# A change to a kernel

A Trainium2 kernel in raw Bass. Each change is traced through the code before it is run; then its result is given, and at the end why.

## The inputs

From the reference program:

~~~python
D_MODEL = 2048
BATCH = 1
SEQ = 256
DEPTH = 2
GRID_W = 64
CTX_LEN = 256
EPS = 1e-6
NA_HEADS = 16
NA_HEAD_DIM = 128
NA_WIDTH = NA_HEADS * NA_HEAD_DIM
NA_KH = 8
NA_KW = 16
SSD_HEAD_DIM = 64
SSD_WIDTH = D_MODEL
SSD_HEADS = SSD_WIDTH // SSD_HEAD_DIM
SSD_GROUPS = 8
SSD_HPG = SSD_HEADS // SSD_GROUPS
SSD_STATE = 128
SSD_CONV = 5
SSD_CHUNK = 128
SSD_XBC = SSD_WIDTH + 2 * SSD_GROUPS * SSD_STATE
SC_WIDTH = D_MODEL
SC_CONV = 3
MIX_WIDTH = NA_WIDTH + SSD_WIDTH
COL_Q = 0
COL_GATE_A = COL_Q + NA_WIDTH
COL_Z = COL_GATE_A + NA_WIDTH
COL_K = COL_Z + SSD_WIDTH
COL_V = COL_K + NA_WIDTH
COL_XBC = COL_V + NA_WIDTH
COL_DT = COL_XBC + SSD_XBC
EVEN_IN = COL_DT + 2 * SSD_HEADS
ODD_IN = 4 * SC_WIDTH
N_EVEN = (DEPTH + 1) // 2
N_ODD = DEPTH // 2
DEPTH_2 = 1
CHUNK = 64
Q_BLOCK = 128
HEAD_DIM = 128
D_MIX = D_MODEL
D_SB = D_MIX // 2
D_CH = D_MIX - D_SB
N_HEADS_SB = D_SB // HEAD_DIM
N_HEADS_CH = D_CH // HEAD_DIM
LEFT_CHUNKS = 8
BAND = LEFT_CHUNKS + 1
REL_CLIP = 256
def setup_inputs(seed=0):
    out = dict(first_inputs(seed))
    for name, value in second_inputs(seed + 1).items():
        if name != "x":
            out[name + "_2"] = value
    return out
def setup_inputs(seed=0):
    import zlib
    import numpy as np
    out = dict(_drawn_inputs(seed))
    spreads = {}
    factors = {'ctx': 2.874,
     'ssd_conv_b': 7.522,
     'ssd_d': 7.229,
     'ssd_norm_g': 4.451,
     'q_norm_g': 8.0,
     'k_norm_g': 8.0,
     'na_rpb': 8.0,
     'norm_g_2': 6.776,
     'q_norm_g_2': 8.0,
     'k_norm_g_2': 8.0,
     'rel_bias_2': 8.0}
    for name, (base, spread) in spreads.items():
        noise = np.random.default_rng([zlib.crc32(name.encode()), seed]).standard_normal(out[name].shape)
        drawn = base * np.exp(spread * noise) if base else spread * noise
        out[name] = jnp.asarray(drawn.astype(out[name].dtype))
    for name, factor in factors.items():
        out[name] = (out[name] * factor).astype(out[name].dtype)
    return out
~~~

## The kernel

This version passes the check below. Parts that the changes do not touch are left out, as marked.

~~~python
from contextlib import ExitStack
import concourse.bass as bass
import numpy as np
from concourse import mybir
F32 = mybir.dt.float32
ALU = mybir.AluOpType
ACT = mybir.ActivationFunctionType
AX = mybir.AxisListType
ds = bass.ds
P = 128
D = 2048
DC = D // P
T = 256
# ... lines 14 to 46 left out
N_CONSTS = _at
# ... lines 48 to 83 left out
def program(nc, ctx, ins, out, scratch, x_scratch, y_scratch, f_scratch, z_scratch):
    def sb(name, *shape):
        return ctx.enter_context(nc.sbuf_tensor(name, [P, *shape], F32))
    def sem(name):
        return ctx.enter_context(nc.semaphore(name))
    w = [sb(f"w{s}", DC, TILE) for s in range(SLOTS)]
    cst = sb("cst", N_CONSTS)
# ... lines 91 to 115 left out
    bank = [ctx.enter_context(nc.psum_tensor(f"bank{i}", [P, 512], F32)) for i in range(6)]
    wide = ctx.enter_context(nc.psum_tensor("wide", [P, 1024], F32))
    def const(name):
        a, n = CONSTS[name]
        return cst[:, a:a + n]
# ... lines 121 to 123 left out
    IDENT, ANTI, ONES, BIG_GE = const("ident"), const("anti"), const("ones"), const("big_ge")
# ... lines 125 to 201 left out
    q2raw, k2raw, q2, k2, znegs = (L(2, T) for _ in range(5))
# ... lines 203 to 207 left out
    zabs, zlog, stay, prob2 = (L(3 * P) for _ in range(4))
# ... lines 209 to 237 left out
    b, g, before = 0, 0, None
    for ph in PHASES:
        BANKS[ph[0]], GROUPS[ph[0]], EARLIER[ph[0]] = b, g, before
        b, g, before = b + ph[1] * ph[2], g + ph[1], ph
    PHASE = {ph[0]: ph for ph in PHASES}
# ... lines 243 to 286 left out
    def banks_of(phase, s):
        if early_phase(phase):
            return ((bank[0], bank[1]), (bank[3], bank[4]))[s % 2]
        return ((bank[0], bank[1]), (bank[2], wide[:, 512:1024]))[(s + (phase == "out2")) % 2]
    def emptied(phase, i, s):
        return BANKS[phase] + i * PHASE[phase][2] + 2 * s + (2 if phase != "out2" else -2)
    def squares_bank(i):
        return wide[:, 0:512] if is_first(i) else bank[4][:, :]
# ... lines 295 to 307 left out
    ada_used, ada_row = sem("ada_used"), sem("ada_row")
# ... lines 309 to 313 left out
    cols_pe, cols_dve, c_exp, c_silu, mod_ready = (
        sem(n) for n in ("cols_pe", "cols_dve", "c_exp", "c_silu", "mod_ready"))
# ... lines 316 to 319 left out
    def names(prefix, *which):
        return [sem(f"{prefix}_{n}") for n in which]
# ... lines 322 to 325 left out
    (s_conv, s_exp, s_silu, s_pads, s_xt, s_xtk, s_xe, s_cb, s_st, s_h, s_dd, s_ed, s_wm, s_yi, s_ys, s_t1, s_yz,
     s_rz, s_yn, s_ft, s_y) = names("ssd", "conv", "exp", "silu", "pads", "xt", "xtk", "xe", "cb", "st", "h", "dd",
# ... lines 328 to 345 left out
    def _(gp):
# ... lines 347 to 370 left out
    def _(sp):
# ... lines 372 to 396 left out
                    sp.dma_start(xrow[:, 2 + tb, :], ins["ctx"][0][tb * P:(tb + 1) * P, :]).then_inc(ctx_in, 16)
        sp.wait_ge(ada_used, 5)
        b, q = EARLY_PE[7]
        sp.dma_start(early(1)[:, 0:2, :], early_columns(b, q, (0, 1))).then_inc(early_half[1], 16)
        sp.dma_start(early(1)[:, 2:4, :], early_columns(b, q, (2, 3))).then_inc(w_loaded[1], 16)
        def slot_free(phase, i, s):
            if isinstance(i, int) and i == 0:
                prev = EARLIER[phase]
                if phase == "ssd":
                    return sp.wait_ge(acc_full, na_filled((39, 37, 38)[s]))
                name, n, per, used = prev
                if phase == "sco":
                    return wide_free(14 + s // 2)
                return sp.wait_ge(acc_full, BANKS[name] + (n - 1) * per + used[s])
            _, _, per, used = PHASE[phase]
            sp.wait_ge(acc_full, BANKS[phase] + (i - 1) * per + used[s])
        def wide_free(d):
            sp.wait_ge(acc_full, BANKS["sc"] + 4 * d + 2)
            sp.wait_ge(t_made, TILES["sc"] + d + 1)
        def na_biases(a):
            at = a * (2 * 465) if isinstance(a, int) else sp.snap(a * (2 * 465))
            wait(sp, na_max, 4 * a)
            for h in range(2):
                for half in range(2):
                    src = bass.AP(ins["na_rpb"].tensor, at + h * 465 + (5 - (1 - half)) * 31 - 48,
                                  [[1, NA_COLS], [31, 6], [1, NA_COLS]])
                    sp.dma_start(hankel[half * 64:half * 64 + 64, h, :, :], src).then_inc(na_hk_in, 16)
        for n in (0, 2, 1, *range(3, 40)):
            if n < 3:
                sp.wait_ge(ada_used, (4, 8, 6)[n])
            else:
                sp.wait_ge(acc_full, na_filled(n - 3))
            at = (COL_Q, COL_GATE, COL_K, COL_V, COL_Z)[n % 5] + (n // 5) * TILE
            if n == 0:
                sp.dma_start(w[0][:, 0:EIGHT, :], w_in[:, 0:EIGHT, at:at + TILE]).then_inc(early_half[0], 16)
                sp.dma_start(w[0][:, EIGHT:DC, :], w_in[:, EIGHT:DC, at:at + TILE]).then_inc(w_loaded[0], 16)
            else:
                load(na_slot(n), w_in[:, :, at:at + TILE])
            if n == 2:
                sp.wait_ge(xt_act, EIGHT)
                sp.dma_start(x_scratch, xT[:, :, :].rearrange("p a b -> p (a b)")).then_inc(x_moved, 16)
            if n % 5 == 1 and n > 5:
                na_biases(n // 5 - 1)
        na_biases(7)
        def ssd(i):
            at = columns(i, COL_X)
            half = [COL_B + i * P, COL_C + i * P] if isinstance(i, int) else [
                sp.snap(i * P + COL_B), sp.snap(i * P + COL_C)]
            if is_first(i):
                sp.wait_ge(acc_full, na_filled(38))
                load(2, w_in[:, :, ds(at, TILE)])
            else:
                slot_free("ssd", i, 0)
                load(0, w_in[:, :, ds(at, TILE)])
            if isinstance(i, int) and i == 1:
                load(2, w_out[0][:, :, TILE:2 * TILE])
            slot_free("ssd", i, 1)
            for n in range(2):
                sp.dma_start(w[1][:, :, n * P:(n + 1) * P], w_in[:, :, ds(half[n], P)]).then_inc(w_loaded[1], 16)
        iterations(sp, 8, ssd)
        def out_proj(i):
# ... lines 458 to 464 stand in the diff
                    sp.wait_ge(y_saved, 16 * 8)
                    sp.dma_start(yT[:, 0:DC, :].rearrange("p a b -> p (a b)"), y_scratch).then_inc(y_back, 16)
                if not (is_first(i) and s == 2):
                    load(s, w_out[s % 2][:, :, ds(at[s // 2], TILE)])
                if is_first(i) and s == 0:
                    sp.wait_ge(f_saved, 16 * 6)
                    sp.dma_start(yT[:, DC:DC + 12, :].rearrange("p a b -> p (a b)"), f_scratch[:, 0:12 * T]).then_inc(f_back, 16)
                if is_first(i) and s == 1:
                    sp.dma_start(xT[:, :, :].rearrange("p a b -> p (a b)"), x_scratch).then_inc(x_moved, 16)
                if is_first(i) and s == 2:
                    sp.wait_ge(f_saved, 16 * 7)
                    sp.dma_start(yT[:, DC + 12:DC + 14, :].rearrange("p a b -> p (a b)"),
                                 f_scratch[:, 12 * T:14 * T]).then_inc(f_back, 16)
        iterations(sp, 4, out_proj)
        def four(phase, src, starts, step, n, peeled=2):
            def body(i):
                at = [c + i * step if isinstance(i, int) else sp.snap(i * step + c) for c in starts]
                for s in range(SLOTS):
                    slot_free(phase, i, s)
                    load(s, src[:, :, ds(at[s], TILE)])
                    if phase == "out2" and s == 1 and is_first(i):
                        ch_biases(3)
            iterations(sp, n, body, peeled)
        def ch_biases(a):
            at = a * (2 * RELN) if isinstance(a, int) else sp.snap(a * (2 * RELN))
            sp.wait_ge(ch_mask, 1)
            wait(sp, ch_max, 4 * a)
            for h in range(2):
                for half, n in ((0, T), (1, T - 64)):
                    src = bass.AP(ins["rel_rev"].tensor, at + h * RELN + 1 + half * 64, [[1, 64], [1, n]])
                    sp.dma_start(hank2[half * 64:half * 64 + 64, h, 0:n], src).then_inc(ch_hk_in, 16)
        for d in range(16):
            at = (3, 1, 2, 0)[d % 4] * D + (d // 4) * 2 * TILE
            for n in range(2):
                s = 2 * (d % 2) + n
                if d < 2:
                    slot_free("sc", 0, s)
                elif n == 0:
                    wide_free(d - 2)
                load(s, w_sc[:, :, at + n * TILE:at + (n + 1) * TILE])
        four("sco", w_sco, [n * TILE for n in range(4)], 4 * TILE, 2)
        four("sb", w_in2, [n * 1024 for n in (0, 1, 3, 2)], TILE, 4)
        def ch(i):
            at = [4096 + n * 1024 + i * TILE if isinstance(i, int) else sp.snap(i * TILE + (4096 + n * 1024))
                  for n in (0, 1, 3, 2)]
            for s in range(SLOTS):
                slot_free("ch", i, s)
                load(s, w_in2[:, :, ds(at[s], TILE)])
                if s == 1 and not is_first(i):
                    ch_biases(i - 1)
        iterations(sp, 4, ch)
        four("out2", w_out2, [n * TILE for n in range(4)], 4 * TILE, 2)
    @block.tensor
    def _(pe):
        def mm(dst, lhsT, rhs, start=True, stop=True, free=False):
            return nc.tensor.matmul(dst, lhsT, rhs, start=start, stop=stop, skip_group_check=free)
        def tr(dst, src, n=P):
            return nc.tensor.transpose(dst, src, IDENT[0:n, 0:n])
        def loaded(s, phase, i):
            pe.wait_ge(w_loaded[s], loads(s, phase, i))
        def accumulate(phase, n, i):
            k = BANKS[phase] + i * PHASE[phase][2] + n
            wait(pe, acc_free, k - 1)
            return bank[n % 2]
        def featured(dst, s, ch, width, ready=None, chunks=range(DC)):
            for kc in chunks:
                if ready:
                    pe.wait_ge(norm_out, ready(kc))
                last = mm(dst, w[s][:, kc, ch * P:(ch + 1) * P], hT[:, kc, 0:width], kc == 0, kc == DC - 1)
            return last
        def tokened(dst, s, tb, width=TILE, weights=None):
            src = w[s] if weights is None else weights
            for kc in range(DC):
                last = mm(dst, hT[:, kc, tb * P:(tb + 1) * P], src[:, kc, 0:width], kc == 0, kc == DC - 1)
            return last
        pe.wait_ge(c_in, 48)
        tr(bank[2][:, 0:32], crow[0:32, :], 32).then_inc(cols_pe, 1)
        def rows_turned(k):
            pe.wait_ge((x_in, ctx_in)[k], 32)
            for m in range(EIGHT):
                n = EIGHT * k + m
                wait(pe, xt_act, n - 1)
                for c in range(2):
                    for tb in range(2):
# ... lines 549 to 554 stand in the diff
        def norm_halves(n, last):
            pe.wait_ge(norm_sum, n + 1)
            mm(bank[2][:, 0:T], ONES, ssq[:, 0:T], True, False)
            mm(bank[2][:, 0:T], ONES, ssq[:, T:2 * T], False, False)
            pe.wait_ge(norm_sq, 2 + 9 * n)
            mm(bank[2][:, 0:T], ONES, last, False, True).then_inc(norm_mm, 1)
        pe.wait_ge(c_silu, 1)
        pair = sil.rearrange("p (a b) -> p b a", a=2)
        def early_place(b, ch):
            at = (b % 2) * 16 + ch * 2
            return bank[0 if b < 2 else 3][:, at:at + 2]
        def early_tile(t):
            b, q = EARLY_PE[t]
            s = EARLY_SLOT[t]
            if t == 6:
                pe.wait_ge(w_loaded[s], 16)
            else:
                pe.wait_ge(early_half[s], 16 * (1 + EARLY_SLOT[:t].count(s)))
            tile = w[s][:, :, :].rearrange("p a b -> p (a b)").rearrange("p (a b) -> p a b", a=4)
            for kc in range(4):
                if kc == 2 and t != 6:
                    pe.wait_ge(w_loaded[s], 16 * (1 + EARLY_SLOT[:t].count(s)))
                for half in range(2):
                    last = mm(wide[0:2, half * 512:(half + 1) * 512], pair[:, 4 * q + kc, :],
                              tile[:, kc, half * 512:(half + 1) * 512], t in (0, 4) and kc == 0, t in (3, 7) and kc == 3)
            last.then_inc(ada_used, 1)
        def early_turn(n, b):
            pe.wait_ge(ada_row, 2 * n + 2)
            for ch in range(8):
                row = arow[n % 2][:, ch // 2, (ch % 2) * P:(ch % 2 + 1) * P]
                last = tr(early_place(b, ch), row, 2)
            return last
        def early_sums(b, k):
            for ch in range(8):
                last = tr(EARLY_BANKS[k][ch // 4][:, (ch % 4) * P:(ch % 4 + 1) * P], eaccs[b][:, k, ch * P:(ch + 1) * P])
            return last
        rows_turned(0)
        early_tile(0)
        early_tile(1)
        early_tile(2)
        rows_turned(1)
        pe.wait_ge(params_in, 16 * 19)
        for n in range(4):
            last = tr(bank[2][:, n * P:(n + 1) * P], prm[:, n, :])
        last.then_inc(cols_pe, 1)
        early_tile(3)
        early_turn(0, 0)
        early_tile(4)
        pe.wait_ge(early_taken, 4)
        pe.wait_ge(xt_act, DC)
# ... lines 605 to 619 stand in the diff
            for qb in range(2):
                mm(bank[3 + qb][:, :], qhat[:, h, qb * P:(qb + 1) * P], khat[:, h, :]).then_inc(na_sc, 1)
        def na_transposes(a, h):
            pe.wait_ge(na_pn, 4 * a + 2 * h + 2)
            wait(pe, na_pts, 2 * a + h)
            for kb in range(4):
                for qb in range(2):
                    last = tr(wide[:, kb * T + qb * P:kb * T + (qb + 1) * P], prob[:, qb, kb * P:(kb + 1) * P])
            last.then_inc(na_pt, 1)
        def na_values(a, h):
            pe.wait_ge(na_pts, 2 * a + h + 1)
            pe.wait_ge(n_made, 7 * a + 6)
            wait(pe, na_y, 2 * a + h)
            for kb in range(4):
                last = mm(bank[5][:, 0:T], vtok[:, kb, h * P:(h + 1) * P], probT[:, kb, :], kb == 0, kb == 3)
            last.then_inc(na_po, 1)
        def late_folded(a):
            pe.wait_ge(late_added, a + 1)
            mm(bank[3][:, 0:32], FOLD, late_rows).then_inc(late_sum, 1)
        def product(dst, weights, tokens, ready=None, turned=False, chunks=range(EIGHT)):
            for kc in chunks:
                if ready:
                    pe.wait_ge(ready[0], ready[1] + kc + 1)
                a, b = weights[:, kc, :], tokens[:, kc, :]
                last = mm(dst, b if turned else a, a if turned else b, kc == 0, kc == EIGHT - 1)
            return last
        def na_unit(i, u, midway=None):
            j = (0, 1, 2, 2, 3, 3, 4)[u]
            n, k = 5 * i + j, 14 * i + 2 * u
            s, turned = na_slot(n), j > 2
            x, sums = (HC, C_SUM) if u in (3, 5) else (H, X_SUM)
            if n > 0:
                pe.wait_ge(w_loaded[s], 16 * (EARLY[s] + n // 3 + 1))
            a = lambda m: bank[0][:, m * P:(m + 1) * P]
            b = lambda m: bank[1][:, m * P:(m + 1) * P]
            wait(pe, acc_free, k - 1)
            if n == 0:
                pe.wait_ge(early_half[0], 48)
                featured(bank[0][:, 0:T], s, 0, T, lambda kc: kc + 1, range(EIGHT))
                pe.wait_ge(w_loaded[0], 16 * (EARLY[0] + 1))
                featured(bank[0][:, 0:T], s, 0, T, lambda kc: kc + 1, range(EIGHT, DC)).then_inc(acc_full, 1)
                featured(bank[1][:, 0:T], s, 1, T).then_inc(acc_full, 1)
                return
            if i == 0 and u == 3:
                pe.wait_ge(norm_out, 2 * DC)
            product(a(0), quarter(s, 0, 0), x(0, 0), None, turned)
            product(a(1), quarter(s, 1, 0), x(0, 1), None, turned)
            t1, t2, t4 = na_places(n)
            if i == 0:
                pe.wait_ge(s_made, 4 if u < 3 else 8)
            pe.wait_ge(na_t, 3 * n - 2)
            product(a(2), t1, sums[1], None, turned)
            pe.wait_ge(na_t, 3 * n - 1)
            product(a(3), t2, sums[2], None, turned).then_inc(acc_full, 1)
            if midway:
                midway()
            pe.wait_ge(acc_free, k)
            product(b(0), quarter(s, 0, 1), sums[3], None, turned)
            product(b(1), quarter(s, 1, 1), sums[4], None, turned)
            pe.wait_ge(na_t, 3 * n)
            product(b(2), t4, x(1, 1), None, turned).then_inc(acc_full, 1)
        def na_sums(i, n, sq):
            pe.wait_ge(na_sqd, 3 * i + n + 1)
            wait(pe, na_lnfree, 3 * i + n)
            mm(bank[2][:, :], ONES, sq).then_inc(na_ss, 1)
        def na(i):
            first = is_first(i)
            a = i - 1
            na_unit(i, 0)
            if not first:
                na_scores(a, 0)
            na_unit(i, 1)
            if not first:
                na_transposes(a, 0)
                na_scores(a, 1)
            na_sums(i, 0, qsq)
            na_unit(i, 2)
            if not first:
                na_values(a, 0)
                na_transposes(a, 1)
            na_unit(i, 3)
            if not first:
                na_values(a, 1)
                late_folded(a)
            na_unit(i, 4)
            if not first:
                pe.wait_ge(mod_ready, i + 1)
            na_sums(i, 1, ksq[:, 0, :])
            na_unit(i, 5, lambda: na_sums(i, 2, ksq[:, 1, :]))
            na_unit(i, 6)
        for i in range(8):
# ... lines 711 to 722 stand in the diff
            mm(o[:, 0:32], LE, fwd(0))
            mm(o[:, 64:96], LE, fwd(1), True, False)
            mm(o[:, 64:96], ONES, fwd(0), False, True)
            mm(o[:, 96:128], GE, bwd(1))
            mm(o[:, 32:64], GE, bwd(0), True, False)
            mm(o[:, 32:64], ONES, bwd(1), False, True)
            mm(o[:, 192:224], GT, fwd(3))
            mm(o[:, 128:160], GT, fwd(2), True, False)
            mm(o[:, 128:160], ONES, fwd(3), False, True)
            mm(o[:, 160:192], LT, bwd(2))
            mm(o[:, 224:256], LT, bwd(3), True, False)
            mm(o[:, 224:256], ONES, bwd(2), False, True).then_inc(d_cs, 1)
        def rows_of_dt():
            pe.wait_ge(d_csout, 3)
            for tb in range(2):
                last = tr(bank[4][0:NDT, tb * P:(tb + 1) * P], cs[:, tb, :])
            last.then_inc(d_rows, 1)
        def ssd_turned(s):
            pe.wait_ge(s_silu, 4 * s + 3)
            wait(pe, s_t1, 2 * s)
            for tb in range(4):
                for c in range(2):
                    tr(wide[:, tb * TILE + c * P:tb * TILE + (c + 1) * P], xc[:, c, tb * P:(tb + 1) * P])
            for jb in range(2):
                last = tr(bank[5][:, jb * P:(jb + 1) * P], bT[:, T + jb * P:T + (jb + 1) * P])
            last.then_inc(s_xt, 1)
        def ssd_pairs(s):
            pe.wait_ge(s_silu, 4 * s + 4)
            for jb in range(2):
                last = mm(bank[2][:, jb * T:(jb + 1) * T], bT[:, jb * P:(jb + 1) * P], cmT[:, :])
            last.then_inc(s_cb, 1)
        def ssd_x(g, part):
            dst = accumulate("ssd", part, g)
            t1, t2, t4 = (x_places[:, m, :, :] for m in range(3))
            a, b = dst[:, 0:T], dst[:, T:2 * T]
            if part == 0:
                pe.wait_ge(s_made, 12)
                product(a, quarter(0, 0, 1), XC(0, 0))
                ssd_turned(g - 1)
                last = product(b, quarter(0, 1, 1), XC(0, 1))
            elif part == 1:
                pe.wait_ge(x_t, 3 * g - 1)
                product(a, t2, XC_SUM[2])
                ssd_pairs(g - 1)
                last = product(b, quarter(0, 0, 0), XC_SUM[3])
            elif part == 2:
                product(a, t1, XC_SUM[1])
                ssd_within(g - 1, 1)
                last = product(b, quarter(0, 1, 0), XC_SUM[4])
            else:
                pe.wait_ge(x_t, 3 * g)
                last = product(a, t4, XC(1, 1))
            last.then_inc(acc_full, 1)
        def ssd(g):
            first = is_first(g)
            s = g - 1
            loaded(2 if first else 0, "ssd", g)
            if first:
                dst = accumulate("ssd", 0, g)
                featured(dst[:, :], 2, 0, T + TC, None, range(EIGHT))
                na_scores(7, 0)
# ... lines 784 to 794 left out
            else:
# ... lines 796 to 799 left out
                wait(pe, s_y, 2 * s)
# ... lines 801 to 816 left out
            featured(dst[:, 0:T], 1, 1, T).then_inc(acc_full, 1)
            if first:
                rows_of_dt()
            if not first:
                ssd_features(s)
        def out_half(cb, ch, half, chunks=range(DC)):
            dst = bank[cb][:, ch * T:(ch + 1) * T]
            for kc in chunks:
                last = mm(dst, w[2 * cb + half][:, kc, ch * P:(ch + 1) * P], yT[:, half * DC + kc, :],
                          half + ch + kc == 0, half + ch == 2 and kc == DC - 1, True)
            return last
        def out_first(cb, ch, chunks=range(DC)):
            if ch == 0:
                loaded(2 * cb, "out", 0)
                pe.wait_ge(acc_free, BANKS["out"] + cb - 1)
            out_half(cb, ch, 0, chunks)
        def ssd_across(s):
            pe.wait_ge(s_h, s + 1)
            pe.wait_ge(s_xtk, s + 1)
            for ib, dst in enumerate((bank[5][:, :], wide[:, 0:512])):
                last = mm(dst, cmT[:, ib * P:(ib + 1) * P], hst)
            last.then_inc(s_ys, 1)
        def ssd_within(s, r):
            if r == 0:
                pe.wait_ge(s_xtk, s + 1)
                wait(pe, s_yz, 1 * s)
            pe.wait_ge(s_wm, 4 * s + r + 1)
            for ib in range(2):
                o = ib * TILE + r * 64
                for jb in range(2):
                    last = mm(bank[4][:, o:o + 64], wm[:, r % 2, jb * T + ib * P:jb * T + (ib + 1) * P],
                              xtk[:, jb, r * 64:(r + 1) * 64], jb == 0, jb == 1)
            last.then_inc(s_yi, 1)
        def ssd_features(s):
            pe.wait_ge(s_yn, 2 * s + 2)
            for c in range(2):
                for ib in range(2):
                    last = tr(bank[3][:, c * T + ib * P:c * T + (ib + 1) * P], yz[:, ib, c * P:(c + 1) * P])
            last.then_inc(s_ft, 1)
        iterations(pe, 8, ssd)
        pe.wait_ge(y_back, 16)
        out_first(1, 0)
        ssd_turned(7)
        ssd_pairs(7)
        out_first(1, 1, range(EIGHT))
        pe.wait_ge(s_xtk, 8)
        pe.wait_ge(s_xe, 8)
        pe.wait_ge(s_y, 14)
        for d in range(2):
            for jb in range(2):
                last = mm(bank[3][:, d * TILE:(d + 1) * TILE], btk[:, jb, :], xe[:, d, jb, :], jb == 0, jb == 1)
        last.then_inc(s_st, 1)
        out_first(1, 1, range(EIGHT, DC))
        ssd_within(7, 0)
        out_first(0, 0)
        ssd_within(7, 1)
        out_first(0, 1)
        ssd_within(7, 2)
        ssd_across(7)
        ssd_within(7, 3)
        loaded(1, "out", 0)
# ... lines 878 to 889 stand in the diff
                for kc in range(EIGHT):
                    last = mm(dst, weights[:, kc, :], tokens[:, kc, :], clears and half + kc == 0, half == 1 and kc == EIGHT - 1, True)
                return last
            s = 2 * (tile % 2) + half
            pair = (bank[3], bank[4]) if tile % 2 == 0 else (bank[0], bank[1])
            loaded(s, "out", tile // 2)
            x, sums, (t1, t2, t4) = OUT_IN[half], OUT_SUM[half], [(sums_x, sums_y)[half][:, m, :, :] for m in range(3)]
            a = lambda m: pair[0][:, m * P:(m + 1) * P]
            b = lambda m: pair[1][:, m * P:(m + 1) * P]
            if half == 0 and tile > 2:
                pe.wait_ge(acc_free, BANKS["out"] + 2 * tile - 2)
            add(a(0), quarter(s, 0, 0), x(0, 0), True)
            add(a(1), quarter(s, 1, 0), x(0, 1), False)
            pe.wait_ge(s_made, 16 + 4 * half)
            pe.wait_ge(o_t, 2 * tile + half - 3)
            add(a(3), quarter(s, 0, 1), sums[3], False)
            last = add(a(2), t2, sums[2], False)
            if half == 1:
                last.then_inc(acc_full, 1)
            add(b(0), t1, sums[1], True)
            add(b(1), quarter(s, 1, 1), sums[4], False)
            last = add(b(2), t4, x(1, 1), False)
            last.then_inc(acc_full if half == 1 else o_half, 1)
        for tile in range(2, 7):
            for half in range(2):
                out_products(tile, half)
        for half in range(2):
            loaded(2 + half, "out", 3)
        pe.wait_ge(acc_free, BANKS["out"] + 12)
        for ch in range(2):
            for k in range(2 * DC):
# ... lines 921 to 927 stand in the diff
                if 4 * i + s == 3:
                    pe.wait_ge(o_made, 2)
                return
            for g in (2 * s, 2 * s + 1):
                pe.wait_ge(acc_free, BANKS[phase] + i * PHASE[phase][2] + g - (1 if phase == "sc" and is_first(i) and g < 2 else 3))
        def seven(phase, s, i, x, sums, rows=None, made=None, turned=False, midway=None, rest=None):
            loaded(s, phase, i)
            banks_free(phase, s, i)
            pair = banks_of(phase, s)
            a = lambda n: pair[0][:, n * P:(n + 1) * P]
            b = lambda n: pair[1][:, n * P:(n + 1) * P]
            t = sums_of(phase, s)
            if rest is None:
                product(a(0), quarter(s, 0, 0), x(0, 0), rows, turned)
            product(a(1), quarter(s, 1, 0), x(0, 1), rows and (rows[0], rows[1] + EIGHT), turned, rest or range(EIGHT))
            pe.wait_ge(t_made, TILES[phase] + 4 * i + s + 1)
            if made is None:
                product(a(3), quarter(s, 0, 1), sums[3], None, turned)
                product(a(2), t[:, 1, :, :], sums[2], None, turned).then_inc(acc_full, 1)
                if midway:
                    midway()
                product(b(0), t[:, 0, :, :], sums[1], None, turned)
                product(b(1), quarter(s, 1, 1), sums[4], None, turned)
                product(b(2), t[:, 2, :, :], x(1, 1), None, turned).then_inc(acc_full, 1)
            else:
                product(b(2), t[:, 2, :, :], x(1, 1))
                summed(phase, s, sums, made)
        def summed(phase, s, sums, made):
            pair, t = banks_of(phase, s), sums_of(phase, s)
            a = lambda n: pair[0][:, n * P:(n + 1) * P]
            b = lambda n: pair[1][:, n * P:(n + 1) * P]
            pe.wait_ge(s_made, made + 1)
            product(a(3), quarter(s, 0, 1), sums[3])
            pe.wait_ge(s_made, made + 2)
            product(b(0), t[:, 0, :, :], sums[1])
            pe.wait_ge(s_made, made + 3)
            product(a(2), t[:, 1, :, :], sums[2]).then_inc(acc_full, 1)
            pe.wait_ge(s_made, made + 4)
            product(b(1), quarter(s, 1, 1), sums[4]).then_inc(acc_full, 1)
        def sc_double(d, midway=None):
            k, s = BANKS["sc"] + 4 * d, 2 * (d % 2)
            lo, hi = slice(0, TILE), slice(TILE, 2 * TILE)
            a, b, c, e = WIDE_BANKS
            q = lambda n, m: wide_quarter(d, n, m)
            t1, t2, t4 = (sums_wide[:, m, :, :] for m in range(3))
            freed = lambda n: pe.wait_ge(acc_free, k + n - 3 if d > 0 else k)
            rows = (norm_out, 2 * DC) if d == 0 else None
            loaded(s, "sc", d // 2)
            freed(0)
            product(a[:, lo], q(0, 0), H(0, 0), rows, True)
            product(a[:, hi], q(1, 0), H(0, 1), rows and (rows[0], rows[1] + EIGHT), True).then_inc(acc_full, 1)
            loaded(s + 1, "sc", d // 2)
            if d == 0:
                pe.wait_ge(t_made, 1)
                product(e[:, lo], t4, H(1, 1), None, True)
                pe.wait_ge(s_made, 21)
                product(b[:, hi], q(0, 1), H_SUM[3], None, True)
                pe.wait_ge(s_made, 22)
                product(c[:, lo], t1, H_SUM[1], None, True)
                pe.wait_ge(s_made, 23)
                product(c[:, hi], t2, H_SUM[2], None, True)
                pe.wait_ge(s_made, 24)
                product(b[:, lo], q(1, 1), H_SUM[4], None, True).then_inc(acc_full, 3)
                return
            freed(1)
            product(b[:, lo], q(1, 1), H_SUM[4], None, True)
            pe.wait_ge(t_half, d + 1)
            product(b[:, hi], q(0, 1), H_SUM[3], None, True).then_inc(acc_full, 1)
            if midway:
                midway()
            freed(2)
            product(c[:, lo], t1, H_SUM[1], None, True)
            pe.wait_ge(t_made, TILES["sc"] + d + 1)
            product(c[:, hi], t2, H_SUM[2], None, True).then_inc(acc_full, 1)
            freed(3)
            product(e[:, lo], t4, H(1, 1), None, True).then_inc(acc_full, 1)
        def rows_to_columns(made, j, free, rows):
            pe.wait_ge(made, j + 1)
            wait(pe, free[0], free[1])
            for f in range(4):
                for tb in range(2):
                    last = tr(wide[:, f * T + tb * P:f * T + (tb + 1) * P], rows[:, tb, f * P:(f + 1) * P])
            return last
        def u_columns(j):
            rows_to_columns(u_made, j, (sc_y, 4 * j), c_rows).then_inc(u_turned, 1)
        def gb_columns(j):
            rows_to_columns(gb_made, j, (u_in, j + 1), h_rows).then_inc(gb_turned, 1)
        for d in range(16):
            j, m = d // 4, d % 4
            if m == 3:
                sc_double(d, lambda: u_columns(j))
            elif m == 0 and j > 0:
                sc_double(d, lambda: gb_columns(j - 1))
            else:
                sc_double(d)
        begun, ended = range(4), range(4, EIGHT)
        pe.wait_ge(sc_y, 12)
        def first_quarters(s):
            loaded(s, "sco", 0)
            banks_free("sco", s, 0)
            product(banks_of("sco", s)[0][:, 0:P], quarter(s, 0, 0), Y(0, 0))
            product(banks_of("sco", s)[0][:, P:2 * P], quarter(s, 1, 0), Y(0, 1), None, False, begun)
        def last_quarter(chunks):
            product(banks_of("sco", 0)[1][:, 2 * P:3 * P], sums_of("sco", 0)[:, 2, :, :], Y(1, 1), None, False, chunks)
        first_quarters(0)
        first_quarters(1)
        gb_columns(3)
        pe.wait_ge(t_made, TILES["sco"] + 1)
        last_quarter(begun)
        pe.wait_ge(sc_y, 16)
        product(banks_of("sco", 0)[0][:, P:2 * P], quarter(0, 1, 0), Y(0, 1), None, False, ended)
        last_quarter(ended)
        summed("sco", 0, Y_SUM, 28)
        seven("sco", 1, 0, Y, Y_SUM, rest=ended)
        for t in range(2, 7):
            seven("sco", t % 4, t // 4, Y, Y_SUM)
        loaded(3, "sco", 1)
        banks_free("sco", 3, 1)
        for ch, dst in enumerate(banks_of("sco", 3)):
            for kc in range(DC):
# ... lines 1048 to 1053 stand in the diff
            mm(bank[3][:, 0:T], k2[:, h, 0:P], q2[:, h, :])
            mm(bank[3][:, T:T + P], k2[:, h, P:T], q2[:, h, P:T]).then_inc(sb_z, 1)
        def sb_weights(a, h):
            pe.wait_ge(sb_stay, 2 * a + h + 1)
            wait(pe, sb_p, 2 * a + h)
            o = bank[4]
            mm(o[:, 0:3 * P], GE, stay, True, False, True)
            mm(o[:, P:T], ONES, stay[:, T:T + P], False, True, True).then_inc(sb_w, 1)
        def values2(phase, a, h, p_ready, src, po, y):
            pe.wait_ge(p_ready, 2 * a + h + 1)
            pe.wait_ge(c_made, TILES[phase] + 4 * a + 4)
            wait(pe, y, 2 * a + h)
            o = bank[5][:, 0:T]
            mm(o, v2[:, 0, h * P:(h + 1) * P], src[:, 0:T], True, False)
            mm(o[:, P:T], v2[:, 1, h * P:(h + 1) * P], src[:, T:T + P], False, True).then_inc(po, 1)
        def sb_one(a):
            sb_weights(a, 0)
            sb_scores(a, 1)
        def sb_two(a):
            values2("sb", a, 0, sb_p, prob2, sb_po, sb_y)
            sb_weights(a, 1)
        def sb_three(a):
            values2("sb", a, 1, sb_p, prob2, sb_po, sb_y)
        def sbreak(i):
            first = is_first(i)
            a = i - 1
            if first:
                seven("sb", 0, i, H, H_SUM, (norm_out, 3 * DC), 32)
            else:
                seven("sb", 0, i, H, H_SUM)
                sb_scores(a, 0)
            seven("sb", 1, i, H, H_SUM, midway=None if first else lambda: sb_one(a))
            seven("sb", 2, i, H, H_SUM, midway=None if first else lambda: sb_two(a))
            if not first:
                sb_three(a)
            seven("sb", 3, i, H, H_SUM, turned=True)
        iterations(pe, 4, sbreak)
        def ch_scores(a, h):
            pe.wait_ge(ch_kq, 2 * a + 2)
            wait(pe, ch_p, 4 * a + 2 * h)
            mm(bank[3][:, 0:P], q2[:, h, 0:P], k2[:, h, 0:P]).then_inc(ch_sc, 1)
            mm(bank[3][:, P:3 * P], q2[:, h, P:T], k2[:, h, :]).then_inc(ch_sc, 1)
        def ch_transposes(a, h):
            pe.wait_ge(ch_pn, 4 * a + 2 * h + 2)
            wait(pe, ch_pts, 2 * a + h)
            for n in range(3):
                last = tr(wide[:, n * P:(n + 1) * P], prob2[:, n * P:(n + 1) * P])
            last.then_inc(ch_pt, 1)
        def ch_sums(i, n, sq):
            pe.wait_ge(ch_sq, 2 * i + n + 1)
            wait(pe, ch_lnfree, 2 * i + n)
            mm(squares_bank(i), ONES, sq.rearrange("p a b -> p (a b)")).then_inc(ch_ss, 1)
        def ch_values(a, h):
            values2("ch", a, h, ch_pts, prob2T, ch_po, ch_y)
        def chband(i):
            first = is_first(i)
            a = i - 1
            seven("ch", 0, i, H, H_SUM)
            if first:
                sb_scores(3, 0)
            else:
# ... lines 1115 to 1155 left out
        def rows(n):
            pe.wait_ge(o_made, n + 1)
            wait(pe, o_rows, n)
            for tb in range(2):
                for c in range(2):
                    last = tr(wide[:, tb * TILE + c * P:tb * TILE + (c + 1) * P], o_col[:, n % 2, c, tb * P:(tb + 1) * P])
# ... lines 1162 to 1169 left out
        for ch, dst in enumerate(banks_of("out2", 3)):
# ... lines 1171 to 1177 left out
    def _(act):
# ... lines 1179 to 1196 left out
        act.dma_start(cst[:, P:N_CONSTS], ins["consts"][:, P:N_CONSTS]).then_inc(consts_in, 16)
# ... lines 1198 to 1211 left out
        def early_rows(n):
            act.wait_ge(ada_used, (4, 8)[n])
            for half in range(2):
                A(arow[n % 2][:, 2 * half:2 * half + 2, :],
                  wide[0:2, half * 512:(half + 1) * 512].rearrange("p (a b) -> p a b", a=2), ACT.Copy).then_inc(ada_row, 1)
# ... lines 1217 to 1234 left out
        act.wait_ge(mod_ready, 1)
# ... lines 1236 to 1387 left out
        def feature_store(s):
            act.wait_ge(s_y, 2 * s + 2)
# ... lines 1390 to 1492 left out
        act.wait_ge(mod_ready, 9)
# ... lines 1494 to 1497 left out
        def sc_double(d):
# ... lines 1499 to 1501 left out
            for n, src in enumerate(WIDE_BANKS):
# ... lines 1503 to 1505 left out
                if m == 3 and n == 1:
                    act.wait_ge(u_turned, j + 1)
                    A(u_pad[:, :, 1:T + 1], wide[:, :].rearrange("p (a b) -> p a b", a=4), ACT.Copy).then_inc(u_in, 1)
# ... lines 1509 to 1600 left out
        def rows_out(n):
# ... lines 1602 to 1604 left out
            A(o_row.rearrange("p a b -> p (a b)"), wide[:, 0:2 * TILE], ACT.Copy).then_inc(o_rows, 1)
# ... lines 1606 to 1617 left out
    def _(dve):
# ... lines 1619 to 1624 left out
        def looped(n, steps, body, last=0):
# ... lines 1626 to 1703 left out
        v.tensor_tensor(mod[:, 0, 0:16, :], bank[0][:, 0:32].rearrange("p (a b) -> p a b", b=2), bias[:, 0:16, :],
                        ALU.add).then_inc(mod_ready, 1)
# ... lines 1706 to 1725 left out
        def na_turned(a, h):
            dve.wait_ge(na_pt, 2 * a + h + 1)
            wait(dve, na_po, 2 * a + h)
            v.tensor_copy(flat(probT), wide[:, :]).then_inc(na_pts, 1)
# ... lines 1730 to 1766 left out
        def late_mod(a):
# ... lines 1768 to 1773 left out
            last.then_inc(mod_ready, 1)
# ... lines 1775 to 1955 left out
        def weights(s, r, link):
            dve.wait_ge(s_ed, 4 * s + r + 1)
            wait(dve, s_yi, 4 * s + max(r - 1, 0))
            wait(dve, s_wm, 4 * s + r)
            at = lambda jb, d: dt[:, jb, ds(d * 32 + 4 * s + r, 1)]
            f, b, o, cb = decay[:, r % 2, 0, :], decay[:, r % 2, 1, :], wm[:, r % 2, :], bank[2]
            blk = lambda n: slice(n * P, (n + 1) * P)
            for dst, src, scalar, c in (
                    (o[:, blk(0)], f[:, blk(0)], at(0, 0), cbf[:, 0, :]), (o[:, blk(1)], f[:, blk(1)], at(0, 0), cb[:, blk(1)]),
                    (o[:, blk(3)], f[:, blk(2)], at(1, 0), cbf[:, 1, :]), (wtmp[:, 0, :], b[:, blk(0)], at(0, 1), cbb[:, 0, :]),
                    (o[:, blk(2)], b[:, blk(1)], at(1, 1), cb[:, blk(2)]), (wtmp[:, 1, :], b[:, blk(2)], at(1, 1), cbb[:, 1, :])):
# ... lines 1967 to 2002 left out
        def combine(s, link):
            dve.wait_ge(s_ys, s + 1)
            for ib, src in enumerate((bank[5][:, :], wide[:, 0:512])):
# ... lines 2006 to 2010 left out
            dve.wait_ge(s_yi, 4 * s + 4)
# ... lines 2012 to 2022 left out
        def features(s):
# ... lines 2024 to 2027 left out
            for c in range(2):
                v.tensor_scalar(chunk(yT, DC + 2 * s + c) if last else yfeat[:, c, :], bank[3][:, c * T:(c + 1) * T],
                                col("ssd_norm_g", 2 * s + c), None, ALU.mult).then_inc(s_y, 1)
# ... lines 2031 to 2065 left out
        def turned(s):
            dve.wait_ge(s_xt, s + 1)
            v.tensor_copy(flat(xtk), wide[:, :])
# ... lines 2069 to 2086 left out
        def combine(phase, i, s, dst, link, turned=False):
# ... lines 2088 to 2207 left out
        dve.wait_ge(mod_ready, 9)
# ... lines 2209 to 2211 left out
        dve.wait_ge(s_y, 16)
# ... lines 2213 to 2235 left out
        def gated(j):
            dve.wait_ge(gb_turned, j + 1)
            y = yT[:, 4 * j:4 * j + 4, :]
            v.tensor_tensor(y, y, wide[:, :].rearrange("p (a b) -> p a b", a=4), ALU.mult).then_inc(sc_y, 4)
# ... lines 2240 to 2345 left out
        def ch_turned(a, h):
            dve.wait_ge(ch_pt, 2 * a + h + 1)
            wait(dve, ch_po, 2 * a + h)
            v.tensor_copy(prob2T, wide[:, 0:3 * P]).then_inc(ch_pts, 1)
# ... lines 2350 to 2444 left out
~~~

## The check

Each version is built for the chip and then run in the instruction-level simulator with its race detector on. The run must end, and the outputs must be finite and agree with the reference within bounds. A version can fail by a data race, a semaphore race, a deadlock, NaN or inf, wrong values, a read of memory that it has not written, or a refusal by the build. The simulator fills memory that was never written with NaN and refuses most reads of bytes that still belong to an earlier tile. The race detector takes semaphore waits and drains, with what follows from them, as order. Queue order serves between TensorE's matmuls and transposes, except in the row-tile case below; on another engine it does not order a compute instruction's write after an earlier compute instruction's read, whatever the distance. It also counts as data races, when nothing orders them, two engines on one PSUM bank and 32-partition quadrant, reads included; two matmuls from different row tiles of one tiling mode into one bank and quadrant; and two Pool instructions in which different Q7 cores both read or both write the same 16 partitions, the cores being counted from each operand's start partition. A wait on an engine's compute instruction covers its earlier compute instructions. Most reads of SBUF or PSUM bytes last written under another tensor's name are refused, padding included.

## Change 1, to the kernel above

~~~diff
--- before.py
+++ after.py
@@ -458,7 +458,7 @@
             at = [sp.snap(i * (2 * TILE) + n * TILE) if not isinstance(i, int) else (2 * i + n) * TILE for n in range(2)]
             for s in range(SLOTS):
                 if is_first(i) and s == 3:
-                    sp.wait_ge(s_y, 16)
+                    sp.wait_ge(s_yi, 32)
                 else:
                     slot_free("out", i, s)
                 if is_first(i) and s == 0:
@@ -549,6 +549,9 @@
                         last = tr(bank[(1, 5)[n % 2]][:, (2 * c + tb) * P:(2 * c + tb + 1) * P],
                                   xrow[:, 2 * k + tb, (2 * m + c) * P:(2 * m + c + 1) * P])
                 last.then_inc(xt_pe, 1)
+        def held(dst, n):
+            for _ in range(n):
+                mm(dst, ONES, cst[:, 0:T])
         def norm_sums(n, width):
             pe.wait_ge(norm_sum, n + 1)
             mm(bank[2][:, 0:width], ONES, ssq[:, 0:width]).then_inc(norm_mm, 1)
@@ -605,15 +608,17 @@
         for k in range(2):
             early_sums(3, k)
         early_tile(5)
-        early_tile(6)
         pe.wait_ge(consts_in, 16)
         pe.wait_ge(cols_dve, 2)
         norm_sums(0, T + TC)
+        held(bank[0][:, T:2 * T], 6)
+        early_tile(6)
         early_tile(7)
         pe.wait_ge(early_taken, 8)
         early_sums(2, 0).then_inc(ada_used, 1)
         early_sums(2, 1)
         early_turn(1, 1).then_inc(ada_used, 1)
+        held(wide[:, 0:T], 5)
         def na_scores(a, h):
             pe.wait_ge(na_kq, 3 * a + 3)
             wait(pe, na_p, 4 * a + 2 * h)
@@ -711,12 +716,12 @@
             na(i)
         def steps_of_dt():
             pe.wait_ge(wdt_in, 16)
-            pe.wait_ge(mod_ready, 9)
             for tb in range(4):
                 last = tokened(bank[2][:, tb * NDT:(tb + 1) * NDT], 0, tb, NDT, wdt)
             last.then_inc(d_full, 1)
         def sums_of_dt():
             pe.wait_ge(d_a, 1)
+            pe.wait_ge(mod_ready, 9)
             F, B = slice(0, 32), slice(32, 64)
             fwd, bwd = lambda tb: dA[:, tb, F], lambda tb: dA[:, tb, B]
             o = bank[3]
@@ -878,12 +883,13 @@
         pe.wait_ge(f_back, 32)
         out_half(0, 0, 1, range(14))
         ssd_features(7)
+        out_half(0, 1, 1, range(14))
         pe.wait_ge(s_y, 16)
         pe.wait_ge(f_back, 32)
         for cb in range(2):
             loaded(2 * cb + 1, "out", 0)
             for ch in range(2):
-                last = out_half(cb, ch, 1, range(14, DC) if cb + ch == 0 else range(DC))
+                last = out_half(cb, ch, 1, range(14, DC) if cb == 0 else range(DC))
             last.then_inc(acc_full, 2)
         def out_products(tile, half):
             def add(dst, weights, tokens, clears):
@@ -921,7 +927,9 @@
                 last = mm(bank[ch][:, 0:T], w[2 + k // DC][:, k % DC, ch * P:(ch + 1) * P], yT[:, k, :],
                           k == 0, k == 2 * DC - 1)
             last.then_inc(acc_full, 1)
+        held(wide[:, 0:T], 2)
         norm_halves(1, squared[:, 1, 1, :])
+        held(wide[:, 0:T], 4)
         def banks_free(phase, s, i):
             if phase == "out2":
                 pe.wait_ge(acc_free, max(BANKS["out2"], emptied("out2", i, s) - 4))
@@ -1048,6 +1056,7 @@
                 last = mm(dst[:, 0:T], w[3][:, kc, ch * P:(ch + 1) * P], yT[:, kc, :], kc == 0, kc == DC - 1)
             last.then_inc(acc_full, 1)
         norm_halves(2, hT[:, DC - 1, 0:T])
+        held(wide[:, 0:T], 3)
         def sb_scores(a, h):
             pe.wait_ge(sb_kq, 2 * a + 2)
             wait(pe, sb_stay, 2 * a + h)
~~~

### Trace

1. The hunks, in diff order.
- H1 (SP, `out_proj`, first trip, s == 3): the wait before `load(3, ...)` into `w[3]` changes from `s_y >= 16` to `s_yi >= 32`.
- H2: new helper `held(dst, n)`, n matmuls `mm(dst, ONES, cst[:, 0:T])` with start and stop set, no wait, no increment.
- H3 (PE prologue): `early_tile(6)` moves below `norm_sums(0, T + TC)`; `held(bank[0][:, T:2 * T], 6)` goes between them; `held(wide[:, 0:T], 5)` follows `early_turn(1, 1)`.
- H4: `pe.wait_ge(mod_ready, 9)` moves from `steps_of_dt` (writes `bank[2]`) to `sums_of_dt` (writes `bank[3]`).
- H5: `out_half(0, 1, 1, range(14))` is issued before `pe.wait_ge(s_y, 16)`; the later loop takes `range(14, DC)` for both ch of cb 0. Touches `bank[0]`, `w[1]`, `yT`.
- H6: `held(wide[:, 0:T], 2)` and `held(wide[:, 0:T], 4)` around `norm_halves(1, ...)`.
- H7: `held(wide[:, 0:T], 3)` after `norm_halves(2, ...)`.

2. H1. Can `s_yi` reach 32? `ssd_within` adds 1 per call, s = 0..7, r = 0..3, so 32 comes from `ssd_within(7, 3)`. Does PE need slot 3 before that? `out_first(1, 0)` loads slot 2, `out_first(0, 0)` slot 0, `loaded(1, "out", 0)` comes after `ssd_within(7, 3)`, and slot 3 is waited for only in the cb loop. No cycle forms. Who still reads `w[3]` memory? The NA phase uses slots by `n % 3` and SSD loads slots 0, 1 and 2, so `w[3]` may carry SSD scratch. The old wait covered DVE's `features(7)`. The new one covers PE up to `ssd_within(7, 3)`, and through `s_wm >= 32` DVE up to `weights(7, 3)`. DVE's `combine(7)`, `features(7)` and ScalarE's work between them are no longer ordered before the DMA write. Whether their buffers lie in `w[3]` is set in lines left out (91 to 201). This question stays open.

3. H2, operands. `ONES` is a 128 x 128 slice of `cst`, the moving operand is `[128, 256]` fp32 in SBUF, and the output is 256 fp32 columns, 1 KiB, inside one bank. This is legal. Columns P upward of `cst` come from `act.dma_start(cst[:, P:N_CONSTS], ...).then_inc(consts_in, 16)`, and `pe.wait_ge(consts_in, 16)` precedes the first `held`. Columns 0..127 hold the identity that `tr` read from the first PE instruction on; that load is left out. Nothing reads the result of `held`.

4. H3, `held(bank[0][:, T:2 * T], 6)`. `early_turn(0, 0)` wrote `bank[0]` through `early_place(0, ch)`, columns 0..15. The printed DVE reader is `v.tensor_tensor(mod[:, 0, 0:16, :], bank[0][:, 0:32]..., bias...).then_inc(mod_ready, 1)`. It needs columns 16..31 too, which `early_place(1, ch)` gives: these come from `early_turn(1, 1)`, issued after the six matmuls. So that read follows them, given the matmul order the Trainium skill page "TensorE: Matmul & The Clock Gate" states (matmuls start and end in program order). Does start=True harm columns 0..15? The Trainium skill page "PSUM — Partial Sum Buffer" says `first_mm` clears the written-bits of the bank, not its data, and transposes overwrite. The data survives. `early_sums(3, k)` writes `EARLY_BANKS`, whose definition is left out; if it includes `bank[0]` columns 256..511, an evacuation could overlap. With `bank[0]` holding `early_place` values, `bank[2]` used by `norm_sums` and `wide` accumulating, the printed lines show no such reader.

5. H3, moving `early_tile(6)`. Its waits (`w_loaded[s] >= 16`) and its `ada_used` increment move with it. Order of increments: tiles 0..3 give 1..4, tile 4 gives 5, tile 5 gives 6, tile 6 gives 7, tile 7 gives 8, unchanged. Does `cols_dve >= 2` or `norm_sum >= 1` depend on `ada_used >= 7`? The printed waits on `ada_used` use 4, 5, 6 and 8; none uses 7. The open group in `wide` (start at t = 4, stop at t = 7) is in a different tensor from `bank[0]` and `bank[2]`, so its bits are untouched.

6. H3, `held(wide[:, 0:T], 5)`. The last reader of `wide` is ScalarE's `early_rows(1)`, two copies each with `.then_inc(ada_row, 1)`, bringing the count to 4. `early_turn(1, 1)` begins with `pe.wait_ge(ada_row, 2 * 1 + 2)`, which is 4. That closes it. The group in `wide` stopped at t = 7, kc = 3.

7. H4. What did `mod_ready >= 9` guard? `late_folded(a)` writes `bank[3][:, 0:32]`, and DVE's `late_mod(a)` increments `mod_ready`: 1 from the early add, then a = 0..7 give 2..9. The read of `bank[3]` by `late_mod(7)` must therefore be over before `sums_of_dt` writes `o = bank[3]`, and the wait now stands there. Is `bank[2]` still free for `steps_of_dt`? Its last NA use is `na_sums(7, 2, ...)`, the 24th, read by ScalarE and released by `na_lnfree`. `na_scores(7, 0)` waits `na_kq >= 24`, which plausibly follows that read. The call site of `steps_of_dt` (lines 784 to 794) is left out. No printed line shows a conflict.

8. H5. `out_half(0, 1, 1, range(14))` writes `bank[0][:, T:2 * T]` from `w[1][:, kc, P:2 * P]` and `yT[:, 16 + kc, :]`, kc = 0..13, chunks 16..29. `loaded(1, "out", 0)` and `pe.wait_ge(f_back, 32)` precede it; the two `f_back` DMAs fill chunks 16..27 and 28..29. Chunks 30 and 31 come from `features(7)` and remain behind `s_y >= 16`. Flags: start is `half + ch + kc == 0`, false; stop needs kc == 15, false here and true in the loop at cb 0, ch 1. Each column range still gets kc 0..15 once: ch 0 as 0..13 then 14..15, ch 1 the same. While these matmuls run, DVE reads `bank[3]` in `features(7)`, a different bank. `acc_full` still rises by 2 per cb.

9. H6. The last use of `wide` before the out phase: `turned(7)` copies it, then `ssd_across(7)` writes `wide[:, 0:512]` and `combine(7)` reads it. `combine(7)` feeds `yz`, which `ssd_features(7)` awaits by `s_yn >= 16`, and PE has also waited `s_y >= 16`, incremented by later DVE instructions. A wait on an engine's compute instruction covers its earlier compute instructions, so that read is ordered. `out_products` uses banks 0, 1, 3 and 4 only. The next writer of `wide` is PE itself in `u_columns(0)` or `sc_double`, later in the queue; `WIDE_BANKS` is left out.

10. H7. In the sc phase `wide` is read by ScalarE's copy into `u_pad` (`u_in`) and by DVE's `gated(j)` (`sc_y` += 4). `gb_columns(3)` waits `u_in >= 4`, and `pe.wait_ge(sc_y, 16)` covers `gated(3)`. Both precede the new matmuls. `banks_of` uses `wide[:, 512:1024]`, the second bank of `wide`; columns 0..255 lie in the first (512 fp32 per bank). A read of the second bank does not collide with these writes. The next printed use of the first bank is `squares_bank(0)` in the ch phase, written with start set.

11. Weighing. Steps 3, 5, 6, 8, 9 and 10 close on printed waits. Three places rest on lines left out: the contents aliased on `w[3]` (step 2), `EARLY_BANKS` (step 4) and the place of `steps_of_dt` (step 7). Each would most likely fail as a data race, and none is shown by the printed code. The riskiest access is the earlier load into `w[3]`, ordered by `sp.wait_ge(s_yi, 32)` after `ssd_within(7, 3)` and the `weights(7, 3)` behind it. The forecast is a pass, with a data race as the most likely alternative.

Verdict before the run: it passes the check (chance of passing: 62 in 100).

### Result

The version passed the check. It also gave the right result on a Trainium2 chip.

## Why change 1 passed

A near version failed with a data race:

~~~text
PsumBankConflict: PSUM bank conflict (core 0): DVE READ(bank0) and the earlier PE WRITE(bank0) both use PSUM bank 0, partitions 0-31, and nothing orders them: the earlier instruction is PE instruction #193 and engine DVE is only synchronized with PE instructions through #188.
Prior Instruction I-931 :  PE Matmult out=[dt.float32@bank0_set+256:[[512, 128], [1, 256]]] in=[dt.float32@cst_set:[[1216, 128], [1, 256]], dt.float32@cst_set+256:[[1216, 128], [1, 128]]] start_tensor_calc=True stop_tensor_calc=True tile_size=(128, 128) tile_position=(0, 0) 
[cut]
~~~

From that version to this one:

~~~diff
--- before.py
+++ after.py
@@ -459,5 +459,5 @@
             for s in range(SLOTS):
                 if is_first(i) and s == 3:
-                    sp.wait_ge(s_y, 16)
+                    sp.wait_ge(s_yi, 32)
                 else:
                     slot_free("out", i, s)
@@ -619,5 +619,5 @@
         early_sums(2, 1)
         early_turn(1, 1).then_inc(ada_used, 1)
-        held(bank[0][:, T:2 * T], 5)
+        held(wide[:, 0:T], 5)
         def na_scores(a, h):
             pe.wait_ge(na_kq, 3 * a + 3)
~~~

The riskiest spot is the destination of the five filler matmuls after `early_turn(1, 1).then_inc(ada_used, 1)`. That increment is PE's last printed signal before DVE's `v.tensor_tensor(mod[:, 0, 0:16, :], bank[0][:, 0:32]...)`, so matmuls issued after it are likely unordered with that read.

In the near version they were `held(bank[0][:, T:2 * T], 5)`. The message names a PE matmul with out `bank0_set+256`, 256 columns, as instruction #193, with DVE synchronized only through #188: 193 − 188 = 5, the five fillers. The reader is likely that add; its wait is not printed. Columns 256..511 and 0..31 are disjoint, yet the rule, in the message and in the Trainium skill page "PSUM — Partial Sum Buffer", goes by bank and quadrant: two engines there collide whatever the address. They agree; on a chip the near version could read wrong values (not run).

The passing line is `held(wide[:, 0:T], 5)`. The last readers of `wide`, the two `early_rows(1)` copies, bring `ada_row` to 4, and `early_turn(1, 1)` waits `ada_row >= 2 * 1 + 2`. The six fillers into `bank[0]` also stand in the passing kernel; they precede that increment, so a wait on it covers them.

The trace in hindsight. Step 6 decided it: `ada_row >= 4` frees `wide` for the five fillers. Step 4 rightly placed the six `bank[0]` fillers before `early_turn(1, 1)`, though DVE's wait is left out. Step 11 ranked the `w[3]` load riskiest; the near version's message points at the filler bank. Resting on left-out lines or a guess: step 2 (aliases on `w[3]`), step 3 (identity load), step 4 (`EARLY_BANKS`), step 7 ("plausibly follows that read"), step 9 (`WIDE_BANKS`). The pass settles these: the detector found no race there.

To carry over. When filler matmuls with no semaphore are added after PE's last increment, check their destination by PSUM bank and quadrant, not by columns: no other engine may be released onto that bank by the earlier increment, and the bank's previous readers must already be waited for.
